# A change to a kernel

A Trainium2 kernel in Tile. Each change is traced through the code before it is run; then its result is given, and at the end why.

## The inputs

From the reference program:

~~~python
D_MODEL = 1024
BATCH = 1
SEQ = 1024
DEPTH = 1
GRID_W = 64
D_MIX = 2 * D_MODEL
SSM_HEADS = 16
SSM_HEAD_DIM = 64
D_SSM = SSM_HEADS * SSM_HEAD_DIM
SSM_GROUPS = 2
HEADS_PER_GROUP = SSM_HEADS // SSM_GROUPS
D_STATE = 128
D_CONV = 5
CHUNK = 128
CONV_DIM = D_SSM + 2 * SSM_GROUPS * D_STATE
NA_HEADS = 16
NA_HEAD_DIM = 64
D_NA = NA_HEADS * NA_HEAD_DIM
NA_MAX_ROWS = 8
NA_COLS = 16
D_FF = 4 * D_MODEL
PROJ_DIM = D_SSM + CONV_DIM + 2 * SSM_HEADS + 3 * D_NA
EPS = 1e-5
kernel_name = "hymba_ssd_natten_sqrelu_block"
_drawn_inputs = setup_inputs
def setup_inputs(seed: int = 0) -> dict:
    key = jax.random.key(seed)
    ks = jax.random.split(key, 20)
    f32 = jnp.float32
    L = DEPTH
    nrm = lambda k, shape, s: jax.random.normal(k, shape, f32) * s
    dt0 = jnp.exp(jax.random.uniform(ks[4], (L, 2, SSM_HEADS), f32, np.log(1e-3), np.log(1e-1)))
    dt_bias = dt0 + jnp.log(-jnp.expm1(-dt0))
    a_log = jnp.log(jax.random.uniform(ks[5], (L, 2, SSM_HEADS), f32, 1.0, 16.0))
    return {
        "x": jax.random.normal(ks[0], (BATCH, SEQ, D_MODEL), f32),
        "norm_mix_w": 1.0 + nrm(ks[1], (L, D_MODEL), 0.02),
        "w_in": nrm(ks[2], (L, D_MODEL, PROJ_DIM), D_MODEL ** -0.5),
        "conv_w": nrm(ks[3], (L, D_CONV, CONV_DIM), D_CONV ** -0.5),
        "conv_b": nrm(ks[6], (L, CONV_DIM), 0.02),
        "dt_bias_fwd": dt_bias[:, 0],
        "dt_bias_bwd": dt_bias[:, 1],
        "a_log_fwd": a_log[:, 0],
        "a_log_bwd": a_log[:, 1],
        "d_skip": 1.0 + nrm(ks[7], (L, SSM_HEADS), 0.02),
        "ssm_norm_w": 1.0 + nrm(ks[8], (L, D_SSM), 0.02),
        "q_norm_w": 1.0 + nrm(ks[9], (L, NA_HEAD_DIM), 0.02),
        "k_norm_w": 1.0 + nrm(ks[10], (L, NA_HEAD_DIM), 0.02),
        "rel_pos_bias": nrm(ks[11], (L, NA_HEADS, 2 * NA_MAX_ROWS - 1, 2 * NA_COLS - 1), 0.1),
        "w_out": nrm(ks[12], (L, D_MIX, D_MODEL), D_MIX ** -0.5),
        "norm_mlp_w": 1.0 + nrm(ks[13], (L, D_MODEL), 0.02),
        "w_mlp_in": nrm(ks[14], (L, D_MODEL, D_FF), D_MODEL ** -0.5),
        "w_mlp_out": nrm(ks[15], (L, D_FF, D_MODEL), D_FF ** -0.5),
    }
def setup_inputs(seed=0):
    import zlib
    import numpy as np
    out = dict(_drawn_inputs(seed))
    spreads = {}
    factors = {'norm_mix_w': 2.885,
     'conv_b': 2.881,
     'd_skip': 8.0,
     'ssm_norm_w': 5.012,
     'q_norm_w': 8.0,
     'k_norm_w': 8.0,
     'rel_pos_bias': 6.867,
     'norm_mlp_w': 3.349}
    for name, (base, spread) in spreads.items():
        noise = np.random.default_rng([zlib.crc32(name.encode()), seed]).standard_normal(out[name].shape)
        drawn = base * np.exp(spread * noise) if base else spread * noise
        out[name] = __import__('jax').numpy.asarray(drawn.astype(out[name].dtype))
    for name, factor in factors.items():
        out[name] = (out[name] * factor).astype(out[name].dtype)
    return out
~~~

## The kernel

This version passes the check below. Parts that the changes do not touch are left out, as marked.

~~~python
from contextlib import ExitStack
import numpy as np
import concourse.bass as bass
import concourse.tile as tile
from concourse import mybir
# ... lines 6 to 11 stand in the diff
PSUM = bass.MemoryType.PSUM
DRAM = bass.MemoryType.DRAM
P = 128
T = 1024
D = 1024
NT = T // P
KD = D // P
PROJ = 5664
OFF_Z, OFF_X, OFF_DT, OFF_Q, OFF_K, OFF_V = 0, 1024, 2560, 2592, 3616, 4640
DFF = 4096
EPS = 1e-5
NEG = -1.0e30
HD = 64
def shape_constants():
    i = np.arange(P)
    ident = np.eye(P, dtype=np.float32)
    tri_f = (i[:, None] <= i[None, :]).astype(np.float32)
    tri_b = (i[:, None] >= i[None, :]).astype(np.float32)
    ones = np.ones((P, P), np.float32)
    cst = np.concatenate([ident, tri_f, tri_b, ones], axis=1)
    lmask = (i[None, :] < i[:, None]).astype(np.int32)
    qi, qj = i // 8, i % 8
    r0 = np.clip(qi - 4, 0, 8)
    r = np.arange(16)
    rowok = (r[None, :] >= r0[:, None]) & (r[None, :] < r0[:, None] + 8)
    parts = []
    for blk, deltas in ((3, (-1, 0, 1)), (0, (0, 1)), (7, (-1, 0))):
        c0 = np.clip(8 * blk + qj - 8, 0, 48)
        for dl in deltas:
            c = 8 * (blk + dl) + np.arange(8)
            colok = (c[None, :] >= c0[:, None]) & (c[None, :] < c0[:, None] + 16)
            ok = rowok[:, :, None] & colok[:, None, :]
            parts.append(np.where(ok, 0.0, NEG).astype(np.float32).reshape(P, P))
    return cst, lmask, np.concatenate(parts, axis=1)
@with_exitstack
def hymba_block(
    ctx: ExitStack,
# ... lines 49 to 63 left out
    w_out,
    norm_mlp_w,
    w_mlp_in,
# ... lines 67 to 71 left out
):
    nc = tc.nc
    mul, add, sub = ALU.mult, ALU.add, ALU.subtract
    cp = ctx.enter_context(tc.tile_pool(name="cp", bufs=1))
    wp = ctx.enter_context(tc.tile_pool(name="wp", bufs=1))
    ps = ctx.enter_context(tc.tile_pool(name="ps", bufs=1, space=PSUM))
    dr = ctx.enter_context(tc.tile_pool(name="dr", bufs=1, space=DRAM))
    phase = {}
    def enter_phase(ph, i, mm, extra):
        phase["ps"] = ph.enter_context(
            tc.tile_pool(name=f"ps{i}", bufs=1, space=PSUM, reuse_waits="tile")
# ... lines 83 to 85 left out
        phase["w"] = [wp] * 3
        phase["r"] = [wp] * 2
        phase["n"] = 0
        if extra:
            wx = ph.enter_context(tc.tile_pool(name=f"wx{i}", bufs=1, reuse_waits="tile"))
            phase["w"] += [wx] * extra
            phase["r"] += [wx]
    def ps_mm(name="mm"):
        return phase["ps"].tile([P, 512], F32, tag="mm", name=name, bufs=phase["mm"])
    def ps_tp(name="tp"):
        return ps.tile([P, 512], F32, tag="tp", name=name, bufs=2)
    def ps_s(name="s"):
        return ps.tile([P, 512], F32, tag="s", name=name, bufs=2)
    def ps_v(name="v"):
        return phase["ps"].tile([P, 512], F32, tag="v", name=name, bufs=phase["v"])
    q_dr = dr.tile([8, 4, HD, T], F32, name="q_dr")
    k_dr = dr.tile([2, 2, 4, P, T], F32, name="k_dr")
    v_dr = dr.tile([NT, P, 16, 2, HD], F32, name="v_dr")
    sz_dr = dr.tile([NT, P, D], F32, name="sz_dr")
    xs_dr = dr.tile([NT, P, D], F32, name="xs_dr")
    y1_dr = dr.tile([NT, P, D], F32, name="y1_dr")
# ... lines 107 to 111 left out
    ident = cp.tile([P, P], F32, name="ident")
    half = cp.tile([P, 8], F32, name="half")
    nc.gpsimd.memset(half, -0.5)
    def load_w(view, lo_eng, n=1024):
# ... lines 116 to 119 left out
        raw = rpool.tile(
            [P, 1024], F32, tag="wraw", name="wraw", bufs=phase["r"].count(rpool)
        )
        hi = pool.tile([P, 1024], F32R, tag="wh", name="wh", bufs=nb)
        lo = pool.tile([P, 1024], F32R, tag="wl", name="wl", bufs=nb)
# ... lines 125 to 133 left out
    def load_w_nat(src, r0, nk, c0, lo_eng):
        tiles = []
        for k2 in range(nk // 2):
            v = src[r0 + 256 * k2 : r0 + 256 * (k2 + 1), c0 : c0 + 512]
            tiles.append(load_w(v.rearrange("(a p) f -> p a f", p=P), lo_eng))
        def get(k):
            hi, lo = tiles[k // 2]
            s = slice((k % 2) * 512, (k % 2) * 512 + 512)
            return hi[:, s], lo[:, s]
        return get
    def load_w_col(src, c0, n, lo_eng):
        v = src[:, c0 : c0 + n]
        hi, lo = load_w(v.rearrange("(k p) f -> p k f", p=P), lo_eng, KD * n)
        def get(k):
            s = slice(k * n, (k + 1) * n)
            return hi[:, s], lo[:, s]
        return get
    def mm3(pt, ah, al, bh, bl, first, last):
        nc.tensor.matmul(pt, lhsT=ah, rhs=bh, start=first, stop=False)
        nc.tensor.matmul(pt, lhsT=ah, rhs=bl, start=False, stop=False)
        return nc.tensor.matmul(pt, lhsT=al, rhs=bh, start=False, stop=last)
    def split_from_psum(hi, lo, src, scalar=None):
        if scalar is None:
            nc.scalar.activation(hi, src, AF.Copy)
            nc.vector.tensor_tensor(lo, src, hi.bitcast(F32), op=sub)
        else:
            nc.scalar.activation(hi, src, AF.Copy, scale=scalar)
            nc.vector.scalar_tensor_tensor(
                lo, src, scalar, hi.bitcast(F32), op0=mul, op1=sub
            )
# ... lines 164 to 168 left out
    def inv_rms(pool, ss, n, width, tag):
        r = pool.tile([P, width], F32, tag=tag, name=tag, bufs=2)
        nc.gpsimd.tensor_scalar(r, ss, 1.0 / n, EPS, op0=mul, op1=add)
        nc.gpsimd.tensor_tensor(r, r, half[:, 0:width], op=ALU.pow)
        return r
# ... lines 174 to 183 left out
    with ExitStack() as ph:
        enter_phase(ph, 1, 3, 1)
        hp = ph.enter_context(tc.tile_pool(name="hp", bufs=1))
# ... lines 187 to 200 left out
        with ExitStack() as p0:
            xp = p0.enter_context(tc.tile_pool(name="xp", bufs=2, side="right", reuse_waits="tile"))
            wb = xp.tile([P, D], F32, name="wb", bufs=1)
# ... lines 204 to 211 left out
            for t in range(NT):
                xt = xp.tile([P, D], F32, tag="xt", name="xt", bufs=6)
                xts.append(xt)
                hn = xp.tile([P, D], F32, tag="hn", name="hn", bufs=2)
                eng = nc.gpsimd if t in (2, 5) else nc.vector
# ... lines 217 to 262 left out
        def proj_col(get, m, h, pt):
            for k in range(KD):
                wh, wl = get(k)
                s = (slice(None), k, slice(h * 512, (h + 1) * 512))
                mm3(pt[0:m, :], wh, wl, hTh[s], hTl[s], k == 0, k == KD - 1)
        with ExitStack() as p1:
            qp = p1.enter_context(tc.tile_pool(name="qp", bufs=2, side="right", reuse_waits="tile"))
# ... lines 270 to 281 left out
            def decays():
                wraw = qp.tile([P, KD, 32], F32, tag="smxr", name="wraw", bufs=1)
# ... lines 284 to 343 left out
                t2 = tmp("t2")
# ... lines 345 to 375 left out
            def xbc(fts):
                todo = []
                for ft in fts:
                    eng = nc.gpsimd if ft > 7 else nc.vector
                    get = early.get(ft) or load_w_col(w_in[0], OFF_X + ft * P, P, eng)
# ... lines 381 to 396 left out
            def conv(ft, ub):
# ... lines 398 to 416 left out
                for g in range(2):
# ... lines 418 to 425 left out
                    pv = pt.rearrange("p (j f) -> p j f", j=4)
# ... lines 427 to 444 left out
            for g in range(2):
                get = load_w_nat(w_in[0], 0, KD, OFF_Z + 512 * g, nc.vector)
# ... lines 447 to 458 left out
        with ExitStack() as p2:
            qp = p2.enter_context(tc.tile_pool(name="qs", bufs=2, side="right", reuse_waits="tile"))
# ... lines 461 to 507 left out
            def gated(y1, c, g):
# ... lines 509 to 512 left out
                ss = qp.tile([P, 1], F32, tag="ss", name="ss")
# ... lines 514 to 517 left out
            def backward(c, g):
# ... lines 519 to 526 left out
                cb = pcb[:, 0:P]
                jk = pcb[:, P : 2 * P]
# ... lines 529 to 537 left out
                for q in range(2):
                    h0 = 8 * g + 4 * q
                    rb = qp.tile([P, 2, 4, P], F32, tag="rb", name="rb", bufs=2)
                    r0 = c * 16 + h0
# ... lines 542 to 561 left out
                    nc.vector.tensor_tensor(
                        gm, rb[:, 0], cb.unsqueeze(1).broadcast_to([P, 4, P]), op=mul
# ... lines 564 to 574 left out
                nc.gpsimd.tensor_tensor(h8(y1), h8(xs), hb(cf), op=mul)
                if c < NT - 1:
                    yo = carried(1, c, g)
                    nc.gpsimd.tensor_tensor(y1, y1, yo, op=add)
                nc.vector.tensor_tensor(y1, y1, pd, op=add)
                if c >= NT // 2:
                    nc.scalar.dma_start(y1_dr[c, :, g * 512 : (g + 1) * 512], y1)
                else:
                    if c > 0:
                        yf = qp.tile([P, 512], F32, tag="yo", name="yf", bufs=1)
                        nc.sync.dma_start(yf, y1_dr[c, :, g * 512 : (g + 1) * 512])
                        nc.gpsimd.tensor_tensor(y1, y1, yf, op=add)
                    gated(y1, c, g)
                if c > 0:
                    xw = qp.tile([P, 512], F32, tag="xw", name="xw", bufs=1)
                    nc.gpsimd.tensor_tensor(h8(xw), h8(xs), hb(wd[:, 1, c, hs]), op=mul)
                    decay_state(1, c, g, xw)
            def forward(c, g):
                hs = slice(8 * g, 8 * g + 8)
                gs = slice(g * 512, (g + 1) * 512)
# ... lines 595 to 598 left out
                if c >= NT // 2:
                    y1 = qp.tile([P, 512], F32, tag="y1", name="y1")
                    nc.sync.dma_start(y1, y1_dr[c, :, gs])
                    nc.gpsimd.tensor_tensor(y1, y1, yo, op=add)
                    gated(y1, c, g)
                if c < NT - 1:
# ... lines 605 to 607 left out
                    nc.gpsimd.tensor_tensor(h8(xw), h8(xs), hb(wd[:, 0, c, hs]), op=mul)
# ... lines 609 to 613 left out
            def qkv_proj(off, g):
                get = load_w_nat(w_in[0], 0, KD, off + 512 * g, nc.vector)
                for b in range(NT):
                    pt = ps_mm("pq")
                    for k in range(KD):
                        s = (slice(None), k, slice(b * P, (b + 1) * P))
                        mm3(pt, hTh[s], hTl[s], *get(k), k == 0, k == KD - 1)
                    yield b, pt, rcol[:, b : b + 1]
            def normed_split(pt, rt, w):
                qn = hp.tile([P, 512], F32, tag="qn", name="qn", bufs=2)
                nc.scalar.activation(qn, pt, AF.Square, scale=rt)
                ss = hp.tile([P, 8], F32, tag="sq", name="sq", bufs=2)
                nc.vector.tensor_reduce(ss, h8(qn), axis=mybir.AxisListType.X, op=add)
                r = inv_rms(hp, ss, HD, 8, "rq")
                nc.vector.scalar_tensor_tensor(
                    h8(qn), h8(pt), rt, hb(r), op0=mul, op1=mul
                )
                tp = ps_tp("ptq")
                for j in range(4):
                    s = slice(j * P, (j + 1) * P)
                    nc.tensor.transpose(tp[:, s], qn[:, s], ident)
                hl = hp.tile([P, 2, 512], F32R, tag="hl", name="hl", bufs=2)
                split_from_psum(hl[:, 0], hl[:, 1], tp, w)
                return hl.bitcast(F32).rearrange("f a (p t) -> f a p t", p=4)
            for g in range(2):
                ps4 = slice(4 * g, 4 * g + 4)
                for b, pt, rt in qkv_proj(OFF_Q, g):
                    hl = normed_split(pt, rt, pcol[:, 80:81])
                    s = slice(b * P, (b + 1) * P)
                    for j in range(2):
                        for a in range(2):
                            nc.scalar.dma_start(
                                q_dr[ps4, 2 * j + (a ^ j), :, s].rearrange("p d t -> d p t"),
                                hl[j * HD : (j + 1) * HD, a],
                            )
                for b, pt, rt in qkv_proj(OFF_K, g):
                    hl = normed_split(pt, rt, pcol[:, 81:82])
                    nc.scalar.dma_start(
                        k_dr[g, :, :, :, b * P : (b + 1) * P].rearrange(
                            "a p f t -> f (a p) t"
                        ),
                        hl.rearrange("f a p t -> f (a p) t"),
                    )
                for b, pt, rt in qkv_proj(OFF_V, g):
# ... lines 658 to 673 stand in the diff
        def split_na(yh, yl, y, eng):
            nc.scalar.activation(yh, y, AF.Copy)
            eng.tensor_tensor(yl, y, yh.bitcast(F32), op=sub)
        def w_out_part(part, yt):
            for f in range(4 * part + len(yt), 4 * part + 4):
                yl = yp.tile([P, T], F32R, tag="yl", name="yl", bufs=4)
                yh = yp.tile([P, T], F32R, tag="yh", name="yh", bufs=4)
                yf = yl.bitcast(F32)
                if f < 8:
                    nc.sync.dma_start(
                        yf.rearrange("p (c f) -> p c f", c=NT),
                        y_dr[:, :, f * P : (f + 1) * P].rearrange("c p f -> p c f"),
                    )
                    pts = []
                    for h in range(2):
                        pt = ps_tp("pty")
                        for j in range(4):
                            c = 4 * h + j
                            nc.tensor.transpose(
                                pt[:, j * P : (j + 1) * P], yf[:, c * P : (c + 1) * P], ident
                            )
                        pts.append(pt)
                    for h in range(2):
                        s = slice(h * 512, (h + 1) * 512)
                        split_from_psum(
                            yh[:, s], yl[:, s], pts[h], pcol[:, 72 + f : 73 + f]
                        )
                else:
                    nc.sync.dma_start(yf, na_dr[f - 8])
                    split_na(yh, yl, yf, nc.gpsimd)
                yt.append((yh, yl))
            for h, t in ((h, t) for h in range(2) for t in range(NT)):
                if t == 0:
                    get = load_w_nat(w_out[0], 512 * part, 4, 512 * h, nc.gpsimd)
                pt = ps_mm("po")
                s = slice(t * P, (t + 1) * P)
                for k in range(4):
                    yh, yl = yt[k]
                    mm3(pt, yh[:, s], yl[:, s], *get(k), k == 0, k == 3)
                d = x2[:, t, h * 512 : (h + 1) * 512]
                if part == 0:
                    nc.sync.dma_start(
                        d, x[0, t * P : (t + 1) * P, h * 512 : (h + 1) * 512]
                    )
                nc.vector.tensor_tensor(d, d, pt, op=add)
                yield
        filler = []
        done = [0]
        def fill(n=1):
            while filler and n:
                try:
                    next(filler[0])
                    n -= 1
                except StopIteration:
                    filler.pop(0)
        def load_qkv(p):
            bp = (b0, b1)[p % 2]
            q = bp.tile([P, 2, T], F32R, tag="q", name="q", bufs=1)
            nc.sync.dma_start(q.bitcast(F32), q_dr[p].rearrange("(h a) d t -> (a d) h t", h=2))
            k = bp.tile([P, 2, T], F32R, tag="k", name="k", bufs=1)
            for j in range(2):
# ... lines 735 to 741 stand in the diff
                v.bitcast(F32).rearrange("t b h e -> t b (h e)"),
                v_dr[:, :, 2 * p : 2 * p + 2].rearrange("b t h a d -> t b (h a d)"),
            )
            return q, k, kl, v
        braw = {}
        def bias_for(h):
            if h % 2 == 0:
                raw = cb.tile([P, 2, 384], F32, tag="braw", name="braw", bufs=1)
                nc.sync.dma_start(
                    raw, t2_dr[h : h + 2].rearrange("h i j k -> (i j) h k")
                )
                braw[0] = raw
            mb = cb.tile([P, 7 * P], F32, tag="mb", name="mb")
            v = braw[0][:, h % 2, :].rearrange("p (r s c) -> p s r c", s=3, c=8)
            for o, a, b in ((0, 0, 3), (3, 1, 3), (5, 0, 2)):
                s = slice(o * P, (o + b - a) * P)
                nc.gpsimd.tensor_tensor(
                    mb[:, s].rearrange("p (s r c) -> p s r c", r=16, c=8),
                    v[:, a:b],
                    nam[:, s].rearrange("p (s r c) -> p s r c", r=16, c=8),
                    op=add,
# ... lines 763 to 766 left out
        def attend(hh, mb, q, k, kl, v, yT):
            hp = slice(HD * hh, HD * hh + HD)
            nmx = ap.tile([P, 8], F32, tag="nmx", name="nmx")
            den = ap.tile([P, 8], F32, tag="den", name="den")
            pv = [ps_v("pv0"), None]
            def weigh(g):
                b0, b1 = max(g - 1, 0), min(g + 2, NT)
                for i in range(2):
                    c0, c1 = max(b0, 4 * i), min(b1, 4 * i + 4)
                    if c0 >= c1:
                        continue
                    first, last = g == 3 * i, g == 4 + 3 * i
                    if first and i:
                        pv[1] = ps_v("pv1")
                    for pt in (pth, ptl):
                        pvm = nc.tensor.matmul(
                            pv[i][:, (c0 - 4 * i) * P : (c1 - 4 * i) * P],
                            lhsT=v[:, g, hh],
                            rhs=pt[:, g, c0 - g + 1 : c1 - g + 1, :],
                            start=first and pt is pth,
                            stop=last and pt is ptl,
                            skip_group_check=True,
                        )
                    if last:
                        yo = to_grid(yT[hp], i)
                        nc.scalar.copy(yo, from_blocks(pv[i][0:HD]))
                        nc.vector.tensor_tensor(
                            yo, yo, from_blocks(pv[i][HD:P]), op=add
                        )
                return pvm
            for b in range(NT):
# ... lines 798 to 801 left out
                qs, ks = slice(b * P, (b + 1) * P), slice(g0 * P, g1 * P)
                pt = ps_s("psc")
                nc.tensor.matmul(
                    pt[:, 0:n], lhsT=q[:, hh, qs], rhs=k[:, hh, ks], start=True, stop=False
                )
                mark = nc.tensor.matmul(
                    pt[:, 0:n], lhsT=q[hp, hh, qs], rhs=kl[hp, ks], start=False, stop=True
# ... lines 809 to 811 left out
                nc.vector.tensor_tensor_reduce(
# ... lines 813 to 817 left out
                    op0=add,
                    op1=ALU.min,
                    accum_out=nmx[:, b : b + 1],
                )
                nc.scalar.activation(
# ... lines 823 to 827 left out
                    accum_out=db,
                )
                nc.vector.reciprocal(db, db)
                nc.vector.tensor_scalar(pr[:, 0:n], pr[:, 0:n], db, None, op0=mul)
                pp = ps_tp("ptp")
                for j in range(m):
                    s = slice(j * P, (j + 1) * P)
                    nc.tensor.transpose(pp[:, s], pr[:, s], ident)
# ... lines 836 to 841 left out
                split_from_psum(hi, lo, pv3)
# ... lines 843 to 847 left out
                        fill()
            weigh(NT - 3)
            weigh(NT - 2)
            return mark, weigh(NT - 1)
        filler += [w_out_part(0, []), w_out_part(1, []), w_out_part(2, [])]
        last = []
        fill(2)
        for p in range(8):
            q, k, kl, v = load_qkv(p)
            if p == 7:
                for j, tag in enumerate(("q", "k", "v")):
                    hl = b0.tile([P, 2, T], F32R, tag=tag, name="hl", bufs=1)
                    yf = hl[:, 1].bitcast(F32)
                    nc.sync.dma_start(yf, na_dr[4 + j])
                    split_na(hl[:, 0], hl[:, 1], yf, nc.gpsimd)
                    last.append((hl[:, 0], hl[:, 1]))
            yT = yt.tile([P, T], F32, tag="yT", name="yT", bufs=1)
            for hh in range(2):
                marks = attend(hh, bias_for(2 * p + hh), q, k, kl, v, yT)
# ... lines 867 to 1017 stand in the diff
                        nc.scalar.activation(c21[:, j], pt, AF.Relu)
# ... lines 1019 to 1065 stand in the diff
                    d0 = (int(n[1]) - 1) * 512
                    nc.sync.dma_start(
                        bq[u][n].rearrange("p (a d) -> p a d", a=2),
                        w_mlp_out[0][r0 : r0 + 256, d0 : d0 + 512].rearrange(
                            "(a p) d -> p a d", p=P
                        ),
                    )
            X = [ps_mm("px2") for _ in range(4)]
            Y = [ps_tp("py2"), ps_tp("py2"), ps_s("py2"), ps_s("py2")]
            if fb == 0:
                for t in range(NT):
                    nc.sync.dma_start(acc[:, t, :], x2_dr[t])
            for i in ORD:
                wa = []
# ... lines 1080 to 1086 stand in the diff
                    elif i == 4:
                        nc.vector.tensor_tensor(q["21"], q["21"], q["t2"], op=sub)
                    src = q[{1: "11", 2: "21", 3: "22", 4: "21", 5: "t1", 6: "t2", 7: "12"}[i]]
                    wa.append((a_split(fb, i, u), w_split(src, nc.gpsimd)))
                if i == 5:
                    Y = [ps_tp("pz2"), ps_tp("pz2"), ps_s("pz2"), ps_s("pz2")]
                for t in range(4):
                    pt = (X if i in (1, 6, 7, 4) else Y)[t]
                    ts = slice(t * P, t * P + P)
                    for u in range(2):
                        (ah, al), (wh, wl) = wa[u]
                        for a in range(2):
                            s = slice(a * 512 + t * P, a * 512 + t * P + P)
                            d = slice(a * 512, a * 512 + 512)
                            chain(
                                pt, ah[:, s], al[:, s], wh[:, d], wl[:, d],
                                i in (1, 2, 5) and u + a == 0, u + a == 2,
                            )
                    th, dh = {1: (0, 0), 2: (0, 0), 6: (0, 1), 3: (0, 1), 5: (1, 1), 7: (1, 1), 4: (1, 0)}[i]
                    tt = 4 * th + t
                    d = acc[:, tt, dh * 512 : (dh + 1) * 512]
                    nc.vector.tensor_tensor(d, d, pt, op=add)
                    if fb == 3 and i in (2, 7, 3, 4):
# ... lines 1110 to 1112 left out
_INS = [
# ... lines 1114 to 1127 left out
    "w_out",
    "norm_mlp_w",
    "w_mlp_in",
    "w_mlp_out",
]
def kernel(**inputs):
# ... lines 1134 to 1137 left out
    given = [(f"in_{n}_dram", np.ascontiguousarray(inputs[n])) for n in _INS]
    shaped = zip(("cst_dram", "lmask_dram", "namask_dram"), shape_constants())
    for name, a in given + list(shaped):
        arrays[name] = a
        args.append(
            nc.dram_tensor(name, a.shape, mybir.dt.from_np(a.dtype), kind="ExternalInput").ap()
        )
    args.append(nc.dram_tensor("out_0_dram", (1, T, D), F32, kind="ExternalOutput").ap())
# ... lines 1146 to 1149 left out
~~~

## The check

Each version is built for the chip and then run in the instruction-level simulator with its race detector on. The run must end, and the outputs must be finite and agree with the reference within bounds. A version can fail by a data race, a semaphore race, a deadlock, NaN or inf, wrong values, a read of memory that it has not written, or a refusal by the build. The simulator fills memory that was never written with NaN and refuses most reads of bytes that still belong to an earlier tile. Tile gives a tile its slot at its first write; tiles of one tag take their slots in the order in which the code first writes them, while other ready work may be reordered; a deadlock over slots is found when the kernel is built.

## Change 1, to the kernel above

~~~diff
--- before.py
+++ after.py
@@ -6,6 +6,7 @@
 from concourse._compat import with_exitstack
 F32 = mybir.dt.float32
 F32R = mybir.dt.float32r
+BF16 = mybir.dt.bfloat16
 I32 = mybir.dt.int32
 AF = mybir.ActivationFunctionType
 ALU = mybir.AluOpType
@@ -658,16 +659,39 @@
                     hl = hp.tile([P, 8, 2, HD], F32R, tag="hl", name="hl", bufs=2)
                     split_from_psum(hl[:, :, 0], hl[:, :, 1], h8(pt), rt)
                     nc.scalar.dma_start(v_dr[b, :, 8 * g : 8 * g + 8], hl.bitcast(F32))
+    ORD = (1, 2, 6, 5, 7, 3, 4)
+    def chain(pt, ah, al, bh, bl, first, last):
+        for a, b, f, l in ((ah, bh, first, False), (ah, bl, False, False), (al, bh, False, last)):
+            nc.tensor.matmul(pt, lhsT=a, rhs=b, start=f, stop=l, skip_group_check=True)
+    ring = {"raw": 0, "hl": 0}
+    def ring_tile(key, pools, tags, dts):
+        n = ring[key]
+        ring[key] += 1
+        pool = pools[n % len(pools)]
+        return [
+            pool.tile([P, 1024], d, tag=t, name=t, bufs=pools.count(pool))
+            for t, d in zip(tags, dts)
+        ]
+    def split_to(hl, src, eng):
+        nc.scalar.activation(hl[0], src, AF.Copy)
+        eng.tensor_tensor(hl[1], src, hl[0].bitcast(F32), op=sub)
+    x2_dr = dr.tile([NT, P, D], F32, name="x2_dr")
+    act_dr = [dr.tile([7, P, 4, 512], F32, name=f"act_dr{i}") for i in range(4)]
     x2s = ExitStack()
     x2p = x2s.enter_context(tc.tile_pool(name="x2p", bufs=1, reuse_waits="tile"))
     x2 = x2p.tile([P, NT, D], F32, name="x2")
+    b0s = ExitStack()
     with ExitStack() as ph:
         enter_phase(ph, 2, 2, 0)
-        cb, yt, b0, yp, b1, ap = (
-            ph.enter_context(
+        b0 = b0s.enter_context(
+            tc.tile_pool(name="b0", bufs=2, side="right", reuse_waits="tile")
+        )
+        pa = ExitStack()
+        yp, cb, yt, b1, ap = (
+            pa.enter_context(
                 tc.tile_pool(name=n, bufs=2, side="right", reuse_waits="tile")
             )
-            for n in ("cb", "yt", "b0", "yp", "b1", "ap")
+            for n in ("yp", "cb", "yt", "b1", "ap")
         )
         nam = cb.tile([P, 7 * P], F32, name="nam", bufs=1)
         nc.sync.dma_start(nam, namask_d)
@@ -735,7 +759,7 @@
                 nc.sync.dma_start(
                     k[j * HD : (j + 1) * HD].bitcast(F32), k_dr[p // 4, 0, p % 4].rearrange("(h d) t -> d h t", h=2)
                 )
-            kl = bp.tile([P, T], F32R, tag="kl", name="kl", bufs=1)
+            kl = bp.tile([P, 2 - p % 2, T], F32R, tag="kl", name="kl", bufs=1)[:, 0]
             nc.sync.dma_start(kl.bitcast(F32), k_dr[p // 4, 1, p % 4])
             v = bp.tile([P, NT, 2, P], F32R, tag="v", name="v", bufs=1)
             nc.sync.dma_start(
@@ -867,151 +891,171 @@
             if p < 7:
                 nc.sync.dma_start(na_dr[p], yT)
             else:
-                yh = b0.tile([P, T], F32R, tag="kl", name="yh", bufs=1)
-                yl = yp.tile([P, T], F32R, tag="yl", name="yl", bufs=4)
-                split_na(yh, yl, yT, nc.vector)
-                last.append((yh, yl))
-        filler.append(w_out_part(3, last))
+                hl = b0.tile([P, 2, T], F32R, tag="kl", name="hl", bufs=1)
+                split_na(hl[:, 0], hl[:, 1], yT, nc.vector)
+                last.append((hl[:, 0], hl[:, 1]))
         for i in (0, 1):
             with tc.issue_after(marks[i].ins):
                 fill()
         fill(-1)
-    ORD = (1, 2, 6, 5, 7, 3, 4)
-    def chain(pt, ah, al, bh, bl, first, last):
-        for a, b, f, l in ((ah, bh, first, False), (ah, bl, False, False), (al, bh, False, last)):
-            nc.tensor.matmul(pt, lhsT=a, rhs=b, start=f, stop=l, skip_group_check=True)
-    ring = {"raw": 0, "hl": 0}
-    def ring_tile(key, pools, tags, dts):
-        n = ring[key]
-        ring[key] += 1
-        pool = pools[n % len(pools)]
-        return [
-            pool.tile([P, 1024], d, tag=t, name=t, bufs=pools.count(pool))
-            for t, d in zip(tags, dts)
-        ]
-    def split_to(hl, src, eng):
-        nc.scalar.activation(hl[0], src, AF.Copy)
-        eng.tensor_tensor(hl[1], src, hl[0].bitcast(F32), op=sub)
-    x2_dr = dr.tile([NT, P, D], F32, name="x2_dr")
-    act_dr = dr.tile([4, 7, P, 4, 512], F32, name="act_dr")
+        get0 = load_w_nat(w_out[0], 1536, 4, 0, nc.gpsimd)
+        pa.close()
+        wq, hA = (
+            b0s.enter_context(tc.tile_pool(name=n, bufs=1, side="right", reuse_waits="tile"))
+            for n in ("wq", "hA")
+        )
+        hc = {}
+        def hc_tile(i, n):
+            if i in (5, 6):
+                tag = {(6, 0): "q", (6, 1): "k", (5, 0): "v", (5, 1): "kl"}[i, n]
+                return b0.tile([P, 4, 512], F32R, tag=tag, name=f"h{i}", bufs=1)
+            return hA.tile([P, 4, 512], F32R, tag=f"h{i}{n}", name=f"h{i}")
+        def side_pair(i, n):
+            t = hA.tile([P, 2, 1024], F32R, tag=f"h{i}{n}", name="wside")
+            return t[:, 0], t[:, 1]
+        for i in (1, 2, 3):
+            hc[i] = [hc_tile(i, n) for n in range(2)]
+        np_ = ph.enter_context(tc.tile_pool(name="np", bufs=2, reuse_waits="tile"))
+        wb = np_.tile([P, D], F32, name="wb2", bufs=1)
+        nc.sync.dma_start(wb, norm_mlp_w.partition_broadcast(P)[:, 0, :])
+        h1 = []
+        for k2 in range(2):
+            raw = wp.tile([P, 1024], F32, tag="wraw", name="wraw", bufs=2)
+            r0 = 1536 + 256 * k2
+            nc.sync.dma_start(
+                raw.rearrange("p (a f) -> p a f", a=2),
+                w_out[0][r0 : r0 + 256, 512:1024].rearrange("(a p) f -> p a f", p=P),
+            )
+            h1.append(side_pair(7, k2))
+            split_to(h1[k2], raw, nc.gpsimd)
+        def get1(k):
+            s = slice((k % 2) * 512, (k % 2) * 512 + 512)
+            return h1[k // 2][0][:, s], h1[k // 2][1][:, s]
+        def turned(src, i, t, tag):
+            pt = tag("ptn")
+            for j in range(4):
+                nc.tensor.transpose(pt[:, j * P : (j + 1) * P], src[:, j * P : (j + 1) * P], ident)
+            s = (slice(None), slice(None), slice(t * P, t * P + P))
+            split_from_psum(hc[i][0][s], hc[i][1][s], pt.rearrange("p (j t) -> p j t", j=4))
+        def factors(t):
+            if t < 4:
+                turned(x2[:, t, 0:512], 1, t, ps_tp)
+                turned(x2[:, t, 512:1024], 2, t, ps_s)
+                return
+            u, v = x2[:, t - 4, :], x2[:, t, :]
+            turned(v[:, 512:1024], 3, t - 4, ps_tp)
+            for o, p, q in (
+                (u[:, 0:512], v[:, 0:512], u[:, 0:512]),
+                (v[:, 0:512], v[:, 512:1024], v[:, 0:512]),
+                (v[:, 512:1024], v[:, 512:1024], u[:, 0:512]),
+                (u[:, 512:1024], u[:, 512:1024], v[:, 512:1024]),
+            ):
+                nc.vector.tensor_tensor(o, p, q, op=sub)
+        before = None
+        for t in (0, 4, 1, 5, 2, 6, 3, 7):
+            xt = x2[:, t, :]
+            for h, get in enumerate((get0, get1)):
+                pt = ps_mm("po")
+                s = slice(t * P, (t + 1) * P)
+                for k in range(4):
+                    yh, yl = last[k]
+                    mm3(pt, yh[:, s], yl[:, s], *get(k), k == 0, k == 3)
+                d = xt[:, h * 512 : (h + 1) * 512]
+                nc.vector.tensor_tensor(d, d, pt, op=add)
+            nc.sync.dma_start(x2_dr[t], xt)
+            jk = np_.tile([P, D], BF16, tag="jk", name="jk", bufs=1)
+            ss = np_.tile([P, 1], F32, tag="ss", name="ss")
+            nc.scalar.activation(jk, xt, AF.Square, accum_out=ss)
+            r = inv_rms(np_, ss, D, 1, "r0")
+            nc.vector.scalar_tensor_tensor(xt, xt, r, wb, op0=mul, op1=mul)
+            if before is not None:
+                factors(before)
+            before = t
+    raws, hls = [wp] * 2 + [wq] * 6, [wp] * 3
+    def raw_tile():
+        return ring_tile("raw", raws, ("wraw",), (F32,))[0]
+    def w_split(src, eng):
+        hl = ring_tile("hl", hls, ("wh", "wl"), (F32R, F32R))
+        split_to(hl, src, eng)
+        return hl
     with ExitStack() as ph:
         phase["ps"] = ph.enter_context(
             tc.tile_pool(name="ps3", bufs=1, space=PSUM, reuse_waits="tile")
         )
         phase["mm"] = 4
-        hq, wq, hA = (
-            ph.enter_context(tc.tile_pool(name=n, bufs=1, side="right", reuse_waits="tile"))
-            for n in ("hq", "wq", "hA")
-        )
-        raws, hls = [wp] * 2 + [wq] * 6, [wp] * 3
-        def raw_tile():
-            return ring_tile("raw", raws, ("wraw",), (F32,))[0]
-        def w_split(src, eng):
-            hl = ring_tile("hl", hls, ("wh", "wl"), (F32R, F32R))
-            split_to(hl, src, eng)
-            return hl
-        hc = {}
-        def hc_tiles(pool, i):
-            hc[i] = [
-                pool.tile([P, 4, 512], F32R, tag=f"{n}{i}", name=f"{n}{i}") for n in ("hh", "hl")
-            ]
-        for i in (1, 2, 3):
-            hc_tiles(hA, i)
-        xq = {
-            (g, th): hq.tile([P, 4, 512], F32, tag="q", name="xq", bufs=4)
-            for th in range(2)
-            for g in range(2)
-        }
-        with ExitStack() as p0:
-            np_ = p0.enter_context(tc.tile_pool(name="np", bufs=2, side="right", reuse_waits="tile"))
-            wb = np_.tile([P, D], F32, name="wb2", bufs=1)
-            nc.sync.dma_start(wb, norm_mlp_w.partition_broadcast(P)[:, 0, :])
-            for t in range(NT):
-                xt = x2[:, t, :]
-                nc.sync.dma_start(x2_dr[t], xt)
-                hn = np_.tile([P, D], F32, tag="hn", name="hn")
-                ss = np_.tile([P, 1], F32, tag="ss", name="ss")
-                nc.scalar.activation(hn, xt, AF.Square, accum_out=ss)
-                r = inv_rms(np_, ss, D, 1, "r0")
-                nc.vector.scalar_tensor_tensor(hn, xt, r, wb, op0=mul, op1=mul)
-                for g in range(2):
-                    pt = (ps_tp if g else ps_s)("ptn")
-                    for j in range(4):
-                        k = 4 * g + j
-                        nc.tensor.transpose(
-                            pt[:, j * P : (j + 1) * P], hn[:, k * P : (k + 1) * P], ident
-                        )
-                    pv = pt.rearrange("p (j t) -> p j t", j=4)
-                    s = (slice(None), slice(None), slice(t % 4 * P, t % 4 * P + P))
-                    i = {(0, 0): 1, (1, 0): 2, (1, 1): 3}.get((g, t // 4))
-                    if i:
-                        split_from_psum(hc[i][0][s], hc[i][1][s], pv)
-                    nc.scalar.copy(xq[g, t // 4][s], pv)
-        x2s.close()
-        hB = ph.enter_context(tc.tile_pool(name="hB", bufs=1, reuse_waits="tile"))
-        def h_sub(out, a, b, i, eng):
-            nc.vector.tensor_tensor(out, a, b, op=sub)
-            if i:
-                hc_tiles(hB, i)
-                split_to(hc[i], out, eng)
-        b11, b12, b21, b22 = xq[0, 0], xq[0, 1], xq[1, 0], xq[1, 1]
-        h_sub(b11, b12, b11, None, None)
-        h_sub(b12, b22, b12, None, None)
-        h_sub(b22, b22, b11, 6, nc.vector)
-        hc_tiles(hB, 5)
-        split_to(hc[5], b11, nc.gpsimd)
-        hc_tiles(hB, 7)
-        split_to(hc[7], b12, nc.vector)
-        h_sub(b21, b21, b22, 4, nc.gpsimd)
-        for fb in range(8):
-            a11, a12, a21, a22 = (raw_tile() for _ in range(4))
-            for a, kh, fh in ((a11, 0, 0), (a12, 1, 0), (a21, 0, 1), (a22, 1, 1)):
-                c0 = fb * 512 + fh * 256
-                nc.sync.dma_start(
-                    a.rearrange("p (k f) -> p k f", k=4),
-                    w_mlp_in[0][kh * 512 : (kh + 1) * 512, c0 : c0 + 256].rearrange(
-                        "(k p) f -> p k f", p=P
-                    ),
-                )
-            cA, cB, sA, sB = (
-                hq.tile([P, 2, 2, 512], F32, tag="q", name="cq", bufs=4) for _ in range(4)
-            )
-            c11, c12, c21, c22 = cA[:, 0], cA[:, 1], cB[:, 0], cB[:, 1]
-            s1, s2, s4 = sA[:, 0], sA[:, 1], sB[:, 0]
-            X = [ps_mm("px1") for _ in range(2)]
-            Y = [ps_tp("py1") for _ in range(2)]
-            Z = [ps_s("pz1") for _ in range(2)]
-            def store(i, src):
-                nc.sync.dma_start(
-                    act_dr[fb // 2, i - 1, :, 2 * (fb % 2) : 2 * (fb % 2) + 2, :], src
-                )
-            def relu2(c):
-                nc.scalar.activation(c, c, AF.Relu)
-                nc.scalar.activation(c, c, AF.Square)
-            w = {}
-            for i in ORD:
-                if i == 1:
-                    w[1] = w_split(a11, nc.gpsimd)
-                    w[2] = w_split(a12, nc.gpsimd)
-                    s1w, s2w = raw_tile(), raw_tile()
-                    nc.vector.tensor_tensor(s1w, a21, a22, op=add)
-                    nc.vector.tensor_tensor(s2w, s1w, a11, op=sub)
-                    nc.vector.tensor_tensor(a21, a11, a21, op=sub)
-                elif i == 6:
-                    w[6] = w_split(s2w, nc.gpsimd)
-                    nc.vector.tensor_tensor(a12, a12, s2w, op=sub)
-                elif i != 2:
-                    w[i] = w_split({5: s1w, 7: a21, 3: a12, 4: a22}[i], nc.gpsimd)
-                wh, wl = w[i]
+        hq = None
+        def t_factor(i):
+            hc[i] = [hc_tile(i, n) for n in range(2)]
+            for t in range(4):
+                u, v = x2[:, t, :], x2[:, t + 4, :]
+                src = {6: v[:, 512:1024], 5: u[:, 0:512], 7: v[:, 0:512], 4: u[:, 512:1024]}[i]
+                turned(src, i, t, ps_s)
+        class Block:
+            def __init__(self, fb):
+                self.fb = fb
+                self.a = {}
+                self.load("11")
+                self.X = [ps_mm("px1") for _ in range(2)]
+                self.w = {}
+            def load(self, *names):
+                for n in names:
+                    if n in self.a:
+                        continue
+                    kh, fh = int(n[1]) - 1, int(n[0]) - 1
+                    self.a[n] = raw_tile()
+                    c0 = self.fb * 512 + fh * 256
+                    nc.sync.dma_start(
+                        self.a[n].rearrange("p (k f) -> p k f", k=4),
+                        w_mlp_in[0][kh * 512 : (kh + 1) * 512, c0 : c0 + 256].rearrange(
+                            "(k p) f -> p k f", p=P
+                        ),
+                    )
+            def split(self, i, hl=None):
+                a = self.a
+                if i != 1:
+                    self.load("12", "21", "22")
+                if i == 6:
+                    a["s1"], a["s2"] = raw_tile(), raw_tile()
+                    nc.vector.tensor_tensor(a["s1"], a["21"], a["22"], op=add)
+                    nc.vector.tensor_tensor(a["s2"], a["s1"], a["11"], op=sub)
+                    nc.vector.tensor_tensor(a["21"], a["11"], a["21"], op=sub)
+                elif i == 3:
+                    nc.vector.tensor_tensor(a["12"], a["12"], a["s2"], op=sub)
+                src = a[{1: "11", 2: "12", 3: "12", 4: "22", 5: "s1", 6: "s2", 7: "21"}[i]]
+                if hl is None:
+                    self.w[i] = w_split(src, nc.gpsimd)
+                else:
+                    split_to(hl, src, nc.gpsimd)
+                    self.w[i] = hl
+            def product(self, i):
+                if i == 2:
+                    self.Y = [ps_tp("py1") for _ in range(2)]
+                elif i == 5:
+                    self.Y = [ps_s("pz1") for _ in range(2)]
+                self.to = self.X if i in (1, 6, 7, 4) else self.Y
+                wh, wl = self.w[i]
                 hh, hl = hc[i]
                 for j in range(2):
-                    pt = {1: X, 6: X, 7: X, 4: X, 2: Y, 5: Z, 3: Z}[i][j]
                     for k in range(4):
                         s = slice(k * 256 + j * P, k * 256 + j * P + P)
                         chain(
-                            pt, wh[:, s], wl[:, s], hh[:, k], hl[:, k],
+                            self.to[j], wh[:, s], wl[:, s], hh[:, k], hl[:, k],
                             i in (1, 2, 5) and k == 0, k == 3,
                         )
+            def tiles(self):
+                cA, cB, sA, sB = (
+                    hq.tile([P, 2, 2, 512], F32, tag="q", name="cq", bufs=4) for _ in range(4)
+                )
+                self.c = {1: cA[:, 0], 2: cA[:, 1], 3: cB[:, 0], 4: cB[:, 1]}
+                self.s = sA[:, 0], sA[:, 1], sB[:, 0]
+            def store(self, i, src):
+                nc.sync.dma_start(
+                    act_dr[self.fb // 2][i - 1, :, 2 * (self.fb % 2) : 2 * (self.fb % 2) + 2, :],
+                    src,
+                )
+            def sums(self, i):
+                c11, c12, c21, c22 = (self.c[n] for n in (1, 2, 3, 4))
+                for j, pt in enumerate(self.to):
                     if i in (1, 6, 5):
                         nc.scalar.copy({1: c11, 6: c12, 5: c22}[i][:, j], pt)
                     elif i == 4:
@@ -1019,47 +1063,94 @@
                     else:
                         c = {2: c11, 7: c22, 3: c12}[i][:, j]
                         nc.vector.tensor_tensor(c, c, pt, op=add)
+                c = {2: c11, 7: c22, 3: c12, 4: c21}.get(i)
+                if c is None:
+                    return
+                if i != 4:
+                    nc.scalar.activation(c, c, AF.Relu)
+                nc.scalar.activation(c, c, AF.Square)
+                s1, s2, s4 = self.s
                 if i == 2:
-                    relu2(c11)
-                    store(1, c11)
+                    self.store(1, c11)
                 elif i == 7:
-                    relu2(c22)
-                    store(4, c22)
+                    self.store(4, c22)
                 elif i == 3:
-                    relu2(c12)
                     nc.vector.tensor_tensor(s1, c12, c22, op=add)
-                    store(5, s1)
+                    self.store(5, s1)
                     nc.vector.tensor_tensor(s2, s1, c11, op=sub)
-                    store(6, s2)
+                    self.store(6, s2)
                     nc.vector.tensor_tensor(c12, c11, c12, op=sub)
-                    store(7, c12)
+                    self.store(7, c12)
                 elif i == 4:
-                    nc.scalar.activation(c21, c21, AF.Square)
-                    store(2, c21)
+                    self.store(2, c21)
                     nc.vector.tensor_tensor(s4, c21, s2, op=sub)
-                    store(3, s4)
+                    self.store(3, s4)
+        k0 = Block(0)
+        k0.split(1)
+        k0.split(2, side_pair(4, 0))
+        factors(3)
+        k0.product(1)
+        factors(7)
+        k0.load("12", "21", "22")
+        t_factor(6)
+        k0.product(2)
+        k1 = Block(1)
+        k1.split(1, side_pair(4, 1))
+        t_factor(5)
+        t_factor(7)
+        k1.product(1)
+        t_factor(4)
+        x2s.close()
+        hq = ph.enter_context(tc.tile_pool(name="hq", bufs=1, reuse_waits="tile"))
+        for fb in range(8):
+            kb = (k0, k1)[fb] if fb < 2 else Block(fb)
+            kb.load("12", "21", "22")
+            kb.tiles()
+            for i in ORD:
+                if i not in kb.w:
+                    kb.split(i)
+                if not (i == 1 and fb < 2 or i == 2 and fb == 0):
+                    kb.product(i)
+                elif i == 1:
+                    kb.to = kb.X
+                else:
+                    kb.to = kb.Y
+                kb.sums(i)
+    b0s.close()
     with ExitStack() as ph:
         phase["ps"] = ph.enter_context(
             tc.tile_pool(name="ps4", bufs=1, space=PSUM, reuse_waits="tile")
         )
-        ap2 = ph.enter_context(tc.tile_pool(name="ap2", bufs=1, side="right", reuse_waits="tile"))
-        wy = ph.enter_context(tc.tile_pool(name="wy", bufs=1, reuse_waits="tile"))
-        xa = ph.enter_context(tc.tile_pool(name="xa", bufs=1, reuse_waits="tile"))
+        xa, wy, ar_, a1, a3, a2, ra = (
+            ph.enter_context(tc.tile_pool(name=n, bufs=1, side="right", reuse_waits="tile"))
+            for n in ("xa", "wy", "ar", "a1", "a3", "a2", "ra")
+        )
+        rb = ph.enter_context(tc.tile_pool(name="rb", bufs=1, reuse_waits="tile"))
         acc = xa.tile([P, NT, D], F32, name="acc")
-        raws, hls = [wp] * 2 + [wy] * 10, [wp] * 3 + [wy] * 3
-        ring["raw"] = ring["hl"] = 0
+        hls[:] = [wy] * 3 + [wp] * 3
+        ring["hl"] = ring["raw"] = 0
+        raw_a = [wp] * 2 + [ra] * 4
+        raw_b = [rb] * 8
+        ahl = [a1] * 2 + [a2] * 2 + [a3] * 2
+        ring["rb"] = ring["ahl"] = 0
+        def raw_of(n):
+            if n in ("11", "21"):
+                return ring_tile("raw", raw_a, ("wraw",), (F32,))[0]
+            return ring_tile("rb", raw_b, ("wraw",), (F32,))[0]
         def a_split(fb, i, u):
-            ar = ap2.tile([P, 1024], F32, tag="ar", name="ar", bufs=4)
+            ar = ar_.tile([P, 1024], F32, tag="ar", name="ar", bufs=4)
             nc.sync.dma_start(
-                ar.rearrange("p (a t) -> p a t", a=2), act_dr[fb, i - 1, :, 2 * u : 2 * u + 2, :]
+                ar.rearrange("p (a t) -> p a t", a=2), act_dr[fb][i - 1, :, 2 * u : 2 * u + 2, :]
             )
-            hl = [ap2.tile([P, 1024], F32R, tag=n, name=n, bufs=5) for n in ("ah", "al")]
-            split_to(hl, ar, nc.vector)
-            return hl
+            pool = ahl[ring["ahl"] % 6]
+            ring["ahl"] += 1
+            t = pool.tile([P, 2, 1024], F32R, tag="ahl", name="ahl", bufs=2)
+            split_to((t[:, 0], t[:, 1]), ar, nc.vector)
+            return t[:, 0], t[:, 1]
         for fb in range(4):
             bq = []
             for u in range(2):
-                bq.append({n: raw_tile() for n in ("11", "21", "12", "22")})
+                bq.append({n: raw_of(n) for n in ("11", "21", "12", "22")})
             for n in ("11", "21", "12", "22"):
                 for u in range(2):
                     r0 = (2 * fb + u) * 512 + (int(n[0]) - 1) * 256
@@ -1080,7 +1171,7 @@
                 for u in range(2):
                     q = bq[u]
                     if i == 6:
-                        q["t1"], q["t2"] = raw_tile(), raw_tile()
+                        q["t1"], q["t2"] = raw_of("t1"), raw_of("t2")
                         nc.vector.tensor_tensor(q["t1"], q["12"], q["11"], op=sub)
                         nc.vector.tensor_tensor(q["t2"], q["22"], q["t1"], op=sub)
                         nc.vector.tensor_tensor(q["12"], q["22"], q["12"], op=sub)
~~~

### Trace

1. The hunks, in order.
- a: adds `BF16`.
- b: moves `chain` and the ring helpers up; `act_dr` becomes four DRAM tiles; `b0` moves to the stack `b0s`, and `yp, cb, yt, b1, ap` to `pa`.
- c: tag `kl` becomes `[P,2,T]` in `b0`, `[P,1,T]` in `b1`.
- d: `last[3]` becomes one `kl` tile; part 3 of `w_out` is inlined in order 0,4,1,5,2,6,3,7 with the norm in place in `x2`; factors are formed token-major, then transposed; `hc` tags live in `hA` and `b0`; class `Block`; an early issue order; `hq` opens after `x2s.close()`.
- e: the sums, ReLU and stores move into `sums`.
- f: last phase gets new pools and the rings `raw_a`, `raw_b`, `ahl`.
- g: `t1`, `t2` come from `raw_of`.

2. Part 3. `fill(-1)` drains parts 0 to 2 into `x2`. `get0` covers rows 1536 to 2047, columns 0:512; `h1` takes r0 = 1536, 1792, columns 512:1024. `get1(3)` reads `h1[1]`, columns 512:1024, that is rows 1920 to 2047, paired with `last[3]`. Is `x2_dr[t]` stored before the in-place norm? The DMA is traced first and the overwrite is a tracked write-after-read. `jk` is a bf16 SBUF output; the accumulator goes to fp32 `ss`, so no low-precision sum arises.

3. Factor algebra. Old: t1 = b12−b11 (hc5), t3 = b22−b12 (hc7), t2 = b22−t1 (hc6), b21−t2 (hc4), with b11 = u[0:512], b21 = u[512:], b12 = v[0:512], b22 = v[512:]. The four new subtractions give u0 = v0−u0, v0 = v1−v0, v1 = v1−u0, u1 = u1−v1: the same values, and `t_factor` maps 5, 7, 6, 4 to u0, v0, v1, u1. Is u overwritten before it is turned? Calls run factors(0), (4), (1), (5), (2), (6) inside the loop, then (3), (7); each t precedes t+4. `product(1)` follows `factors(3)`, so all four column blocks of `hc[1]` are written.

4. Slot reuse, early tags. `q,k,v,kl` in `b0` are 8192 bytes in both shapes and free after the t=7 matmuls; `t_factor(6)` and `(5)` come later. `h70/h71` hold `h1` until t=7. `h40` holds `k0.w[2]` until `k0.product(2)`, `h41` holds `k1.w[1]` until `k1.product(1)`; both precede `t_factor(4)`. `b1` closes with `pa`; its last readers are in `attend` at p=7.

5. Raw ring, 2 slots in `wp` (n%8 = 0,1), 6 in `wq`. k0: 11 → n0. `k0.split(2)` loads 12, 21, 22 → n1, n2, n3. k1: 11 → n4. fb=0: s1, s2 → n5, n6. fb=1: n7, n8 (wp), n9 (wp), s1 n10, s2 n11. Can n8, n9 get slots? n0 frees at k0's `split(6)`, n1 at `split(3)`, both in fb=0. At fb=1 `wq` holds n4, n7, n10, n11: four of six. fb=2: n12 to n15, then s1, s2 = n16, n17 in `wp`, freed by fb=1's splits 7 and 4. fb=7: n42 to n47, all `wq`. No cycle forms.

6. Ring `wh/wl`, three slots. `get0` holds two until t=7; `k0.split(1)` takes the third. `k0.split(6)` waits only for part 3; w5 follows, w7 needs `k0.w[1]`, released by `product(1)`.

7. PSUM. `ps` holds 4 banks, `ps3` 4, after `ps2` closes. `mm`: k0.X and k1.X fill all four; k2.X is first written after k0's `sums(4)`. `tp`: `factors(3)`, `factors(7)` use it before `k0.product(2)` takes both slots; later `t_factor` calls use `ps_s` only, so nothing needs `tp` until k1's `product(2)`, after `k0.sums(2)`. `s`: k0's `product(5)` follows `t_factor(4)`. `k0.sums` depends on `hq`, hence on the last `x2` readers, the transposes in `t_factor(4)`, whose `s` slots free through splits into `hc[4]`, released in step 4.

8. Accumulation. The Trainium skill, "PSUM — Partial Sum Buffer", states that a first matmul clears the written-bits of its own bank only and that a synchronised read mid-group is allowed. X starts at i=1 and adds 6, 7, 4; each tile owns a bank, so interleaved transposes leave its bits alone. Y is rebound at i=5, and i=3 adds to that pair, as Z did. At fb=0, `sums(1)` gets `kb.X`, `sums(2)` gets `kb.Y`; at fb=1, i=2 runs `split` and `product`. The copy in `sums(1)` precedes `product(6)` in the trace.

9. Weight factors. `split(2)` reads a12 before i=3 overwrites it with a12−s2; `split(1)` precedes the i=6 sums, which read a11 without changing it. Old code formed a12−s2w at i=6 from the same values. In `sums`, i=4 keeps ReLU from PSUM then Square; the stores match the old indices.

10. Last phase rings. `raw_a`: four tiles per fb; fb=0 n0 to n3, fb=1 n4, n5 (`ra`), n6, n7 (`wp`), fb=3 n12 to n15. First writes run u0.11, u1.11, u0.21, u1.21, but no fb asks more than a pool holds. `rb`: 4 + 4 = 8 of 8; fb+1's loads wait for fb's last reads. Do those waits block the sync queue ahead of fb's `ar` loads? They are traced after them and depend only on earlier work. `hls[:]` is mutated in place, so `w_split` sees it; two pairs per i, with 3+3 slots; `ahl` two per i from 2-slot pools. Lines 1110 to 1112 are left out.

11. Space, KiB per partition. `wp` 8+24 = 32. Attention: `b0` grows 4; `yp` stays. Around part 3: wp 32, x2 32, b0 32, wq 24, hA ten tags × 8 = 80 gives 200; `np` adds wb2 4096, jk 2048 and two small tags, about 206.1; `cp` has `ident` 512 bytes, `half` 32 bytes, and tiles in lines left out. In bytes: 204800 + 6144 + 544 + about 128 = 211616. The Trainium skill, "SBUF — State Buffer", gives about 208 KiB, leaving about 1,200 bytes for the unseen tiles; `pcol` at column 81 needs at least 328. Before `x2` closed in the MLP phase, the old peak was 32+32+32+24+48 plus `np` 12 = 180, later 32+32+24+48+64 = 200. MLP: `hq` 32 replaces `x2`, 200. Last phase: 32 + xa 32, wy 24, ar 16, ahl 48, ra 16, rb 32 = 200.

12. Correction to step 11: `hA` tags are h10, h11, h20, h21, h30, h31, h70, h71, h40, h41, ten in all, so the 80 stands. Pool order: `np` closes before `x2p` on the left; on the right `pa` closes before `wq`, `hA` open above `b0`.

13. Weighing. No wrong factor, unwritten read or slot cycle appears in the printed lines. The thinnest margin is SBUF at 211616 bytes plus the unseen `cp` tiles; the printed total stays under the limit. The riskiest new access is the in-place overwrite of `x2` halves in `factors`, closed by the order `(0, 4, 1, 5, 2, 6, 3, 7)` with `factors(3)` before `factors(7)`. The forecast is a pass, with a space refusal the first alternative and a slot deadlock the second.

Verdict before the run: it passes the check (chance of passing: 66 in 100).

### Result

The version passed the check. It also gave the right result on a Trainium2 chip.

## Why change 1 passed

A near version deadlocked:

~~~text
DeadlockException: Deadlock detected!
Tile wraw_9677 (needed by I-9679, InstTensorTensor from kernel.py::1012) is waiting for a slot of tag 'wraw' (without tag= or offset=, a tile's tag is its name) of pool 'wq' (bufs=6); all of that tag's slots are held by wraw_9203, wraw_9205, wraw_9321, wraw_9323, wraw_9325, wraw_9327.
Tile wraw_9463 (needed by I-9465, InstTensorTensor from kernel.py::1012) is waiting for a slot of tag 'wraw' (without tag= or offset=, a tile's tag is its name) of pool 'wp' (bufs=2); all of that tag's slots are held by wraw_9199, wraw_9201.
If the tiles on a line above must be live at the same time, raise bufs= for their tag or give some of them another tag.
[cut]
~~~

From that version to this one:

~~~diff
--- before.py
+++ after.py
@@ -995,7 +995,14 @@
                 self.fb = fb
                 self.a = {}
-                for n, kh, fh in (("11", 0, 0), ("12", 1, 0), ("21", 0, 1), ("22", 1, 1)):
+                self.load("11")
+                self.X = [ps_mm("px1") for _ in range(2)]
+                self.w = {}
+            def load(self, *names):
+                for n in names:
+                    if n in self.a:
+                        continue
+                    kh, fh = int(n[1]) - 1, int(n[0]) - 1
                     self.a[n] = raw_tile()
-                    c0 = fb * 512 + fh * 256
+                    c0 = self.fb * 512 + fh * 256
                     nc.sync.dma_start(
                         self.a[n].rearrange("p (k f) -> p k f", k=4),
@@ -1004,8 +1011,8 @@
                         ),
                     )
-                self.X = [ps_mm("px1") for _ in range(2)]
-                self.w = {}
             def split(self, i, hl=None):
                 a = self.a
+                if i != 1:
+                    self.load("12", "21", "22")
                 if i == 6:
                     a["s1"], a["s2"] = raw_tile(), raw_tile()
@@ -1085,4 +1092,5 @@
         k0.product(1)
         factors(7)
+        k0.load("12", "21", "22")
         t_factor(6)
         k0.product(2)
@@ -1097,4 +1105,5 @@
         for fb in range(8):
             kb = (k0, k1)[fb] if fb < 2 else Block(fb)
+            kb.load("12", "21", "22")
             kb.tiles()
             for i in ORD:
~~~

The weakest place was the `wraw` ring, `[wp] * 2 + [wq] * 6`: eight slots, shared by `k0` and `k1`, which the new order starts early. The rule comes from the check and the message: a tile takes its slot at its first write, and a cycle over slots is found at build.

In the near version `Block.__init__` loaded all four quarters. `k0` took n0 to n3 and `k1` took n4 to n7: two `wp` slots and all six `wq` slots. `k0.split(6)` then asked for s1, s2 as n8, n9, both in `wp`. Those slots hold `k0`'s 11 and 12. Tile 11 frees only after `a["s2"]` is written, and 12 only after `split(3)`, which reads s2. The message fits: an `InstTensorTensor` waits in 'wp' (bufs=2), held by wraw_9199 and wraw_9201, and six tiles fill 'wq'. The 'wq' waiter is likely `k1`'s s1, n10. No program was built.

Now the constructor runs only `self.load("11")`. `k1` takes n4 alone, so `k0`'s s1, s2 land on n5, n6, free `wq` slots. `kb.load("12", "21", "22")` in the loop gives `k1` n7 to n9 after `k0`'s reads. The added `k0.load` is inert, since `k0.split(2, ...)` has already loaded those tiles.

The trace in hindsight. Step 5 decided it: numbering the ring put `k0`'s s1, s2 on n5, n6 in `wq`, the placement the near version lacked.

Step 5, "fb=7: n42 to n47, all `wq`. No cycle forms", skipped fb=3 to 6; fb=4 also holds both `wp` slots (n24, n25) with s1, s2 on n28, n29, so the finding stands.

The sum in step 11 holds in "the old peak was ... `np` 12 = 180", taken for the MLP phase before `x2` closed: `wb2` 4 plus `hn` 2 × 4 is 12, and wp 32, x2 32, hq 32, wq 24, hA 48 and 12 do give 180.

Step 3 is false in "factors(0), (4), (1), (5), (2), (6) inside the loop, then (3), (7)": at t=7 `factors(before)` also runs `factors(3)` inside the loop, so the later `factors(3)` is a repeat. The repeat is harmless, because `x2[:, 3]` is unchanged until `factors(7)`.

Step 11 rested on left-out `cp` tiles; the build and the chip run settle the space doubt and the slot doubt.

To carry over. When a change starts the next block early on a round-robin ring of tile slots, number every ring request in trace order and check that no temporary lands in a pool whose slots are all held by tiles that free only after that temporary is written.
